# A change to a kernel

A Trainium2 kernel in Tile. Each change is traced through the code before it is run; then its result is given, and at the end why.

## The inputs

From the reference program:

~~~python
D_MODEL = 1024
BATCH = 1
SEQ = 256
DEPTH = 2
N_HEADS = 16
HEAD_DIM = D_MODEL // N_HEADS
CONV_WIDTH = 31
D_FF = ((8 * D_MODEL // 3) + 127) // 128 * 128
N_EXPERTS = 8
TOP_K = 2
Q_BLOCK = 128
EPS = 1e-6
N_A_LAYERS = (DEPTH + 1) // 2
N_B_LAYERS = DEPTH - N_A_LAYERS
N_DENSE = (DEPTH + 1) // 2
N_MOE = DEPTH // 2
FORGET_BIAS_MEAN = 2.0
N_MIXERS = 2
N_POOL_LAYERS = (DEPTH + 1) // 2
N_ATTN_LAYERS = DEPTH // 2
POOL_WINDOWS = (2, 4, 8, 16)
N_POOL_GROUPS = len(POOL_WINDOWS)
POOL_GC = D_MODEL // N_POOL_GROUPS
HEAD_DIM_2 = 64
N_HEADS_2 = D_MODEL // HEAD_DIM_2
N_KV_HEADS = 4
N_GROUPS = N_HEADS_2 // N_KV_HEADS
WINDOW = 128
BLOCK = 128
QKV_DIM = (N_HEADS_2 + 2 * N_KV_HEADS) * HEAD_DIM_2
D_FF_2 = 2816
CONV_W = 3
RMS_EPS = 1e-6
_drawn_inputs = setup_inputs
def setup_inputs(seed=0):
    out = dict(first_inputs(seed))
    for name, value in second_inputs(seed + 1).items():
        if name != "x":
            out[name + "_2"] = value
    return out
def setup_inputs(seed=0):
    import zlib
    import numpy as np
    out = dict(_drawn_inputs(seed))
    spreads = {}
    factors = {'pool_b_2': 2.817, 'attn_b_qkv_2': 4.136, 'ffn_conv_b_2': 3.291}
    for name, (base, spread) in spreads.items():
        noise = np.random.default_rng([zlib.crc32(name.encode()), seed]).standard_normal(out[name].shape)
        drawn = base * np.exp(spread * noise) if base else spread * noise
        out[name] = jnp.asarray(drawn.astype(out[name].dtype))
    for name, factor in factors.items():
        out[name] = (out[name] * factor).astype(out[name].dtype)
    return out
~~~

## The kernel

This version passes the check below. Parts that the changes do not touch are left out, as marked.

~~~python
import numpy as np
import concourse.bass as bass
import concourse.tile as tile
from concourse import mybir
F32 = mybir.dt.float32
F32R = mybir.dt.float32r
I32 = mybir.dt.int32
AF = mybir.ActivationFunctionType
ALU = mybir.AluOpType
AX = mybir.AxisListType
PSUM = bass.MemoryType.PSUM
P = 128
S = 256
D = 1024
NT = D // P
FF = 2816
NP_FF = FF // 256
EPS = 1e-6
NEG = -1.0e30
NE = 8
# ... lines 21 to 27 stand in the diff
CONST_A = [(n, 8) for n in VECS] + [
    ("cbin", 16), ("cwdw", 8 * TAPS), ("cbdw", 8), ("lng", 8), ("lnb", 8), ("cbo", 8),
    ("ident", 128), ("one", 128)]
CONST_B = [("pb", 8), ("psc", 8), ("bq", 8), ("bk", 2), ("bv", 256), ("sink", 16),
           ("fw0", 132), ("fb0", 44), ("fw1", 132), ("fb1", 44), ("bf", 1), ("rb", 8),
           ("wf", 128), ("rw", 64), ("triu", 128), ("strict", 128), ("cmask", 128),
           ("iota", 128), ("dist", 384), ("lt8", 64)]
def offsets(layout):
    off, n = {}, 0
    for name, w in layout:
        off[name] = (n, w)
        n += w
    return off, n
OFF_A, NA = offsets(CONST_A)
OFF_B, NB = offsets(CONST_B)
QPERM = [h for i in range(4) for h in (i, 4 + i)] + [h for i in range(4) for h in (8 + i, 12 + i)]
ATT1 = "q0 q1 s0 v00 v01 t0 s1 p0 q2 v10 t1 s2 p1 v11 q3 o0 t2 s3 p2 o1 o2:0123 t3 o2:45+ p3 o2:67+ o3".split()
ATT2 = "q0 q1 s0 v q2 t0 s1 p0 q3 t1 s2 p1 o0 t2 s3 p2 o1 o2:0123 t3 o2:45+ p3 o2:67+ o3".split()
def unit_plan():
    u = []
    for p in range(4):
        u.append(("conv", "colm", "conv_w_in", 1024 + 256 * p))
        u.append(("conv", "colm", "conv_w_in", 256 * p))
    for p in range(4):
        u.append(("conv", "row", "conv_w_out", 256 * p))
    def ffn(ph, gate, up, g0, u0, down):
        for p in range(NP_FF):
            u.append((ph, "col", gate, g0 + 256 * p))
            u.append((ph, "col", up, u0 + 256 * p))
            if p > 1:
                u.append((ph, "row", down, 256 * (p - 2)))
        for p in (NP_FF - 2, NP_FF - 1):
            u.append((ph, "row", down, 256 * p))
    ffn("ffn", "gate", "up", 0, 0, "down")
    for p in range(4):
        u.append(("att", "col", "w_kvf", 256 * p))
    for what in ATT1:
        if what[0] == "q":
            u.append(("att", "col", "w_q", 256 * int(what[1])))
        elif what[0] == "v":
            u.append(("att", "half", "w_kvf", (4 * int(what[2]), 1024 + 512 * int(what[1]))))
        elif what[0] == "o" and what[-1] != "+":
            u.append(("att", "row", "w_o", 256 * int(what[1])))
    for e in range(NE):
        for c in range(5):
            for w in ("mgate", "mup"):
                for k0 in (0, 4):
                    u.append(("moe", "half", (w, e), (k0, 512 * c)))
            for r in range(2):
                u.append(("moe", "row", ("mdown", e), 512 * c + 256 * r))
        u.append(("moe", "col", ("mgate", e), 2560))
        u.append(("moe", "col", ("mup", e), 2560))
        u.append(("moe", "row", ("mdown", e), 2560))
    u.append(("pool", "pool", "pool", 0))
    ffn("ffa", "in0", "in0", FF, 0, "out0")
    u.append(("at2", "col", "qkv", 1024))
    for what in ATT2:
        if what[0] == "q":
            u.append(("at2", "colq", "qkv", int(what[1])))
        elif what[0] == "v":
            u.append(("at2", "col", "qkv", 1280))
        elif what[0] == "o" and what[-1] != "+":
            u.append(("at2", "rowq", "o2", int(what[1])))
    ffn("ffb", "in1", "in1", FF, 0, "out1")
    return u
PLAN = unit_plan()
def moe_unit(e, c, part):
    return e * EXP_UNITS + 6 * c + part
def moe_order():
    seq = [(e, c) for e in range(NE) for c in range(6)]
    out = []
    for i, (e, c) in enumerate(seq):
        out += [moe_unit(e, c, q) for q in range(4 if c < 5 else 2)]
        if i:
            pe, pc = seq[i - 1]
            out += [moe_unit(pe, pc, q) for q in ((4, 5) if pc < 5 else (2,))]
    pe, pc = seq[-1]
    out += [moe_unit(pe, pc, 2)]
    return out
BAND = -1
def consumption(phases):
    order = []
    base = {}
    for i, (ph, *_r) in enumerate(PLAN):
        base.setdefault(ph, i)
    for ph in ("conv", "ffn", "att", "moe", "pool", "ffa", "at2", "ffb"):
        if ph not in phases:
            continue
        idx = [i for i, r in enumerate(PLAN) if r[0] == ph]
        if ph == "moe":
            order += [base["moe"] + k for k in moe_order()]
        elif ph == "pool":
# ... lines 120 to 123 left out
def pack_weights(I):
    src = {
        "conv_w_in": I["conv_w_in"][0], "conv_w_out": I["conv_w_out"][0],
        "gate": I["ffn_w_gate"][0], "up": I["ffn_w_up"][0], "down": I["ffn_w_down"][0],
# ... lines 128 to 138 left out
    for i, (_ph, kind, name, a) in enumerate(PLAN):
# ... lines 140 to 147 left out
        elif kind == "colm":
            dst.reshape(P, 2, 8, P)[...] = w[:, a:a + 256].reshape(8, P, 2, P).transpose(1, 2, 0, 3)
        elif kind == "colq":
            n = 256 * a
            dst.reshape(P, 8, 256)[...] = w[:, cols[n:n + 256]].reshape(8, P, 256).transpose(1, 0, 2)
        elif kind == "half":
            k0, n0 = a
            dst.reshape(P, 4, 512)[...] = \
                w[k0 * P:(k0 + 4) * P, n0:n0 + 512].reshape(4, P, 512).transpose(1, 0, 2)
        elif kind == "row":
            dst.reshape(P, 2, 1024)[...] = w[a:a + 256].reshape(2, P, 1024).transpose(1, 0, 2)
        elif kind == "rowq":
# ... lines 160 to 185 left out
def pack_consts(I):
# ... lines 187 to 194 left out
    c.update({
# ... lines 196 to 200 left out
        "cwdw": I["conv_w_dw"][0].reshape(TAPS, 8, P).transpose(2, 1, 0).reshape(P, 8 * TAPS),
        "cbdw": vec(I["conv_b_dw"][0]), "lng": vec(I["conv_ln_g"][0]), "lnb": vec(I["conv_ln_b"][0]),
# ... lines 203 to 217 left out
    I = {k: np.asarray(v) for k, v in I.items()}
# ... lines 219 to 221 left out
class Stream:
    def __init__(self, nc, pools, ws, band, order, native):
        self.nc, self.ws, self.band, self.order, self.native = nc, ws, band, order, native
        self.rawp, self.hp, self.lp = pools
        self.raw, self.hi, self.lo = {}, {}, {}
        self.nload = self.nh = self.nl = self.pos = 0
        self.beyond = set()
    def load(self, room=None):
# ... lines 230 to 234 left out
            t = self.rawp.tile([P, 2048], F32, name="raw")
        else:
            self.beyond.add(i)
# ... lines 238 to 241 left out
        self.raw[i] = t
# ... lines 243 to 245 left out
            self.raw[i] = self.rawp.tile([P, 2048], F32, name="raw")
# ... lines 247 to 254 left out
    def h(self, most=9):
        while most and self.nh < min(len(self.order), self.pos + HL_BUFS + 1):
            i = self.nh
            if i not in self.native:
                if i not in self.raw:
                    break
                most -= 1
                self.hi[i] = self.hp.tile([P, 2048], F32R, name="wh")
                self.nc.scalar.activation(out=self.hi[i], in_=self.raw[i], func=AF.Copy)
            self.nh += 1
    def l(self, most=9):
        while most and self.nl < min(self.nh, self.pos + HL_BUFS):
            i = self.nl
            if i not in self.native:
                most -= 1
                t = self.lp.tile([P, 2048], F32R, name="wl")
                self.nc.vector.tensor_tensor(out=t, in0=self.raw.pop(i), in1=self.hi[i].bitcast(F32),
                                             op=ALU.subtract)
# ... lines 273 to 277 left out
        return (self.raw[i], None) if i in self.native else (self.hi[i], self.lo[i])
# ... lines 279 to 296 left out
class Builder:
    def __init__(self, tc, A, phases, dump, ctx):
# ... lines 299 to 302 left out
        self.rawp = ep(tc.tile_pool(name="rawp", bufs=RAW_BUFS))
# ... lines 304 to 306 left out
        self.wk = ep(tc.tile_pool(name="wk", bufs=2))
        self.sm = ep(tc.tile_pool(name="sm", bufs=3))
        self.dram = ep(tc.tile_pool(name="dram", bufs=1, space=bass.MemoryType.DRAM))
        self.ps = ep(tc.tile_pool(name="ps", bufs=4, space=PSUM))
# ... lines 311 to 318 left out
        native = {i for i, o in enumerate(order) if o == BAND or PLAN[o][2] == "conv_w_in"}
        self.st = Stream(nc, (self.rawp, self.hp, self.lp), A["ws"], A["band"], order, native)
# ... lines 321 to 331 left out
    def c(self, name, i=0, n=None):
        if name in OFF_A:
            t, (o, w) = self.ca, OFF_A[name]
        else:
            t, (o, w) = self.cb, OFF_B[name]
        if n is None:
            return t[:, o:o + w]
        return t[:, o + i:o + i + n]
    def big(self, dt, name):
        return self.b8.tile([P, 2048], dt, name=name, tag="b8")
    def bank(self, tag, dt=F32):
        return self.ps.tile([P, 512], dt, name="ps_" + tag, tag=tag)
# ... lines 344 to 349 left out
    def unit_B(self, tag, xs):
        H, L = self.st.cur()
        ps = self.bank(tag)
# ... lines 353 to 362 left out
    def acc_new(self):
        return [self.bank("acc") for _ in range(4)]
    def unit_down(self, acc, acts, first, last, tiles=range(NT)):
        units = [self.st.cur(i) for i in range(len(acts))]
        for j in tiles:
            o = acc[j // 2][:, (j % 2) * S:(j % 2 + 1) * S]
            for i, (xh, xl) in enumerate(acts):
                H, L = units[i]
                for m in range(2):
                    w = slice(m * 1024 + j * P, m * 1024 + j * P + P)
                    a = slice(m * S, (m + 1) * S)
                    self.mm3(o, H[:, w], L[:, w], xh[:, a], xl[:, a],
                             first and i == 0 and m == 0 and j % 2 == 0, last and i == len(acts) - 1 and m == 1)
    def parts(self):
        t = self.wk.tile([P, 1024], F32R, name="parts", tag="y4", bufs=4)
        return t[:, 0:512], t[:, 512:1024]
    def split(self, src, h, l):
        self.nc.scalar.activation(out=h, in_=src, func=AF.Copy)
        self.nc.vector.tensor_tensor(out=l, in0=src, in1=h.bitcast(F32), op=ALU.subtract)
    def rows(self, t, b):
        return t[:, b * 512:(b + 1) * 512]
    def x2(self, b):
        return self.x[:, 2 * b:2 * b + 2, :].rearrange("p a s -> p (a s)")
    def sum_mm(self, ps, col, sq, b, first, last):
        for jj in range(2):
            for t in range(2):
                self.mm(ps[:, col + 2 * t:col + 2 * t + 2],
                        sq[:, jj * S + t * P:jj * S + t * P + P], self.one[:, 0:2],
                        first and b == 0 and jj == 0 and t == 0, last and b == 3 and jj == 1 and t == 1)
    def sums_pe(self, tiles):
        ps = self.bank("g")
# ... lines 394 to 396 left out
    def sums(self, total):
        ps = self.bank("g")
# ... lines 399 to 401 left out
    def plus(self, t, u):
        self.nc.vector.tensor_tensor(out=t, in0=t, in1=u, op=ALU.add)
# ... lines 404 to 410 left out
    def rstd(self, ss):
        v = self.sm.tile([P, 2], F32, name="v")
        self.nc.vector.tensor_scalar(v, ss, 1.0 / D, EPS, op0=ALU.mult, op1=ALU.add)
# ... lines 414 to 416 left out
    def rsqrt(self, v, n=2):
# ... lines 418 to 421 left out
        nc.vector.tensor_scalar(y.bitcast(I32), yi, -1, 0x5F3759DF, op0=ALU.mult, op1=ALU.add)
        for _ in range(3):
# ... lines 424 to 428 left out
            nc.vector.scalar_tensor_tensor(y2, b, 1.5, y, op0=ALU.add, op1=ALU.mult)
            y = y2
        return y
    def bcast(self, r, name="rb", tag="g"):
        return self.bcast_out(self.bcast_mm(r, tag), name)
    def bcast_mm(self, r, tag):
        ps = self.bank(tag)
# ... lines 436 to 438 left out
    def bcast_out(self, ps, name="rb"):
        rb = self.wk.tile([P, S], F32, name=name, tag="rb")
        self.nc.scalar.activation(out=rb, in_=ps[:, :S], func=AF.Copy)
        return rb
    def rb2(self, rb):
        return rb[:, None, :].to_broadcast([P, 2, S])
    def v2(self, t):
        return t.rearrange("p (a s) -> p a s", a=2)
    def square(self, b):
        sq = self.wk.tile([P, 512], F32, name="sq", tag="w1", bufs=4)
        self.nc.scalar.activation(out=sq, in_=self.x2(b), func=AF.Square)
        return sq
    def gained_h(self, b, gain, xs):
        for j in (2 * b, 2 * b + 1):
            self.nc.scalar.activation(out=xs[0][:, j * S:(j + 1) * S], in_=self.x[:, j, :], func=AF.Copy,
                                      scale=self.c(gain, j, 1))
    def gained_l(self, b, gain, xs):
        for j in (2 * b, 2 * b + 1):
            w = slice(j * S, (j + 1) * S)
            self.nc.vector.scalar_tensor_tensor(xs[1][:, w], self.x[:, j, :], self.c(gain, j, 1),
                                                xs[0][:, w].bitcast(F32), op0=ALU.mult, op1=ALU.subtract)
    def added(self, acc, bias=None):
        def upd(b):
            if bias is None:
                self.nc.vector.tensor_tensor(out=self.x2(b), in0=self.x2(b), in1=acc[b], op=ALU.add)
                return
            for j in (2 * b, 2 * b + 1):
                self.nc.vector.scalar_tensor_tensor(
                    self.x[:, j, :], acc[b][:, (j % 2) * S:(j % 2 + 1) * S],
                    self.c(bias, j, 1), self.x[:, j, :], op0=ALU.add, op1=ALU.add)
        return upd
    def residual(self, upd, gain):
        xs = (self.big(F32R, "xh"), self.big(F32R, "xl")) if gain else None
        sqs = []
        for b in range(4):
            if upd is not None:
                upd(b)
            if xs:
                self.gained_h(b, gain, xs)
                if b:
                    self.gained_l(b - 1, gain, xs)
            if b > 1:
                self.plus(sqs[0], sqs[b - 1])
            sqs.append(self.square(b))
        if xs:
            self.gained_l(3, gain, xs)
        total = self.fold(self.plus(sqs[0], sqs[3]))
        if xs:
            self.st.h()
            self.st.l(1)
        return xs, total
    def conv(self):
        nc, st = self.nc, self.st
        W = TAPS - 1 + S
        xg = self.big(F32, "xg")
        self.table(AF.Sigmoid)
        sqs = []
        for b in range(4):
            sqs.append(self.square(b))
            for j in (2 * b, 2 * b + 1):
                nc.vector.tensor_scalar(xg[:, j * S:(j + 1) * S], self.x[:, j, :], self.c("gm0", j, 1), None,
                                        op0=ALU.mult)
            if b:
                self.plus(sqs[0], sqs[b])
        r = self.stats(self.fold(sqs[0]))
        xr = self.big(F32, "xr")
        cc = self.big(F32, "cc")
        def product(ps, unit, m, x):
            for k in range(NT):
                w = m * 1024 + k * P
                self.mm(ps[:, m * S:(m + 1) * S], unit[:, w:w + P], x[:, k * S:(k + 1) * S], k == 0, k == NT - 1)
        def diag(p):
            out = []
            for k0 in range(0, PE_TAPS[p], 8):
                dg = self.big(F32, "dg")
                n = min(8, PE_TAPS[p] - k0)
                for m in range(2):
                    for k in range(n):
                        i = m * n + k
                        nc.scalar.activation(out=dg[:, i * P:(i + 1) * P], in_=self.ident, func=AF.Copy,
                                             scale=self.c("cwdw", (2 * p + m) * TAPS + k0 + k, 1))
                out.append((dg, k0, n))
            return out
        def taps_pe(p, dgs, up):
            ps = self.bank("acc")
            for dg, k0, n in dgs:
                for m in range(2):
                    for k in range(n):
                        i = m * n + k
                        self.mm(ps[:, m * S:(m + 1) * S], dg[:, i * P:(i + 1) * P],
                                up[:, m * W + k0 + k:m * W + k0 + k + S],
                                k0 + k + m == 0, k0 + k == PE_TAPS[p] - 1)
            return ps
        def out(p, m):
            return cc[:, (2 * p + m) * S:(2 * p + m + 1) * S]
        def glu(p, gps, aps, up, m):
            w = slice(m * S, (m + 1) * S)
            t = self.wk.tile([P, S], F32, name="gs")
            g, a = gps[:, w], aps[:, w]
            if p == 0:
                nc.vector.tensor_tensor(out=t, in0=g, in1=rb, op=ALU.mult)
                a = self.wk.tile([P, S], F32, name="us")
                nc.vector.tensor_tensor(out=a, in0=aps[:, w], in1=rb, op=ALU.mult)
                g = t
# ... lines 543 to 556 stand in the diff
            up = self.wk.tile([P, 2 * W], F32, name="up", tag="w1", bufs=4)
            for m in range(2):
                nc.gpsimd.memset(up[:, m * W:m * W + TAPS - 1], 0.0)
            return up
        def token_sums(ps, col, tile, start, stop):
            for jj in range(2):
                for t in range(2):
                    self.mm(ps[:, col + 2 * t:col + 2 * t + 2], tile[:, jj * S + t * P:jj * S + t * P + P],
                            self.one[:, 0:2], start and jj + t == 0, stop and jj + t == 2)
# ... lines 566 to 572 stand in the diff
        for p in range(4):
            dg = diag(p)
# ... lines 575 to 603 stand in the diff
            st.adv()
            lin = st.cur()[0]
# ... lines 606 to 636 stand in the diff
            token_sums(ss, 4, sq[b], b == 0, False)
# ... lines 638 to 643 stand in the diff
        d = self.sm.tile([P, 2], F32, name="dmu")
        nc.vector.tensor_scalar(d, ss[:, 0:4:2], 1.0 / D, None, op0=ALU.mult)
        v = self.sm.tile([P, 2], F32, name="v")
        nc.vector.tensor_scalar(v, ss[:, 4:8:2], 1.0 / D, EPS, op0=ALU.mult, op1=ALU.add)
        d2 = self.sm.tile([P, 2], F32, name="dmu2")
        nc.vector.scalar_tensor_tensor(d2, d, -1.0, d, op0=ALU.mult, op1=ALU.mult)
        nc.vector.tensor_tensor(out=v, in0=v, in1=d2, op=ALU.add)
        r = self.rsqrt(v)
        rb = self.bcast(r)
        nc.vector.tensor_tensor(out=d, in0=d, in1=r, op=ALU.mult)
        drb = self.bcast(d)
        sh, sl = self.big(F32R, "sh"), self.big(F32R, "sl")
        for b in range(4):
            nc.vector.tensor_tensor(out=self.v2(self.rows(cc, b)), in0=self.v2(self.rows(cc, b)),
                                    in1=self.rb2(rb), op=ALU.mult)
            nc.vector.tensor_tensor(out=self.v2(self.rows(cc, b)), in0=self.v2(self.rows(cc, b)),
                                    in1=self.rb2(drb), op=ALU.subtract)
            for j in (2 * b, 2 * b + 1):
                o = cc[:, j * S:(j + 1) * S]
                nc.scalar.activation(out=o, in_=o, func=AF.Silu, scale=self.c("lng", j, 1),
                                     bias=self.c("lnb", j, 1))
            nc.scalar.activation(out=self.rows(sh, b), in_=self.rows(cc, b), func=AF.Copy)
            if b < 2:
                st.l(1)
            nc.vector.tensor_tensor(out=self.rows(sl, b), in0=self.rows(cc, b),
                                    in1=self.rows(sh, b).bitcast(F32), op=ALU.subtract)
        st.h()
        st.l()
        acc = self.acc_new()
        for p in range(2):
            self.unit_down(acc, [(self.rows(sh, p), self.rows(sl, p))], p == 0, False)
            st.done()
        self.unit_down(acc, [(self.rows(sh, p), self.rows(sl, p)) for p in (2, 3)], False, True)
        st.adv()
        st.adv()
        return acc
    def ffn(self, xs, total, conv=None):
        nc, st = self.nc, self.st
        acc = None
        prev = None
        rb = None
        def scaled(ps, name):
            t = self.wk.tile([P, 512], F32, name=name)
            nc.vector.tensor_tensor(out=self.v2(t), in0=self.v2(ps), in1=self.rb2(rb), op=ALU.mult)
            st.h()
            st.l()
            return t
        def convolved(ps, tile0, name):
            W = S + 2
            up = self.wk.tile([P, 2 * W], F32, name="cu", tag="w1", bufs=4)
            u3 = up.rearrange("p (a w) -> p a w", a=2)
            nc.gpsimd.memset(u3[:, :, 0:2], 0.0)
            nc.vector.tensor_tensor(out=u3[:, :, 2:W], in0=self.v2(ps), in1=self.rb2(rb), op=ALU.mult)
            o = self.wk.tile([P, 512], F32, name=name)
            for m in range(2):
                nc.scalar.activation(out=o[:, m * S:(m + 1) * S], in_=up[:, m * W:m * W + S], func=AF.Identity,
                                     scale=self.c(f"fw{conv}", 3 * (tile0 + m), 1),
                                     bias=self.c(f"fb{conv}", tile0 + m, 1))
            st.h()
            st.l()
            for k in (1, 2):
                for m in range(2):
                    q = o[:, m * S:(m + 1) * S]
                    nc.vector.scalar_tensor_tensor(q, up[:, m * W + k:m * W + k + S],
                                                   self.c(f"fw{conv}", 3 * (tile0 + m) + k, 1), q,
                                                   op0=ALU.mult, op1=ALU.add)
            return o
        def gate_out(p, gps):
            t = scaled(gps, "gs") if conv is None else convolved(gps, 22 + 2 * p, "gs")
            sg = self.wk.tile([P, 512], F32, name="sg")
            nc.scalar.activation(out=sg, in_=t, func=AF.Silu)
            return sg
        pend = []
        for p in range(NP_FF):
            gps = self.unit_B("g", xs)
            st.adv()
            if p:
                sg = gate_out(p, gps)
                ups = self.unit_B("g", xs)
            else:
# ... lines 724 to 726 left out
                rb = self.bcast(r)
                sg = gate_out(p, gps)
            st.adv()
            u = scaled(ups, "us") if conv is None else convolved(ups, 2 * p, "us")
            nc.vector.tensor_tensor(out=u, in0=u, in1=sg, op=ALU.mult)
            ah, al = self.parts()
            nc.scalar.activation(out=ah, in_=u, func=AF.Copy)
            if len(pend) == 2:
                if acc is None:
                    acc = self.acc_new()
                self.unit_down(acc, [pend.pop(0)], p == 2, False)
                st.adv()
                st.h()
            nc.vector.tensor_tensor(out=al, in0=u, in1=ah.bitcast(F32), op=ALU.subtract)
            st.l()
            pend.append((ah, al))
        self.unit_down(acc, pend, False, True)
        st.adv()
        st.adv()
        return acc
    def unit_A(self, ps, xs, t, k0, nk, n, first, last):
        H, L = self.st.cur()
        for k in range(nk):
            a = slice((k0 + k) * S + t * P, (k0 + k) * S + t * P + P)
            w = slice(k * n, (k + 1) * n)
            self.mm3(ps, xs[0][:, a], xs[1][:, a], H[:, w], L[:, w], first and k == 0, last and k == nk - 1)
    def scaled_rows(self, ps, dst, rb):
        self.nc.vector.tensor_tensor(out=self.v2(dst), in0=self.v2(ps), in1=self.rb2(rb), op=ALU.mult)
    def gates_f(self, xs, rb, wfh, wfl):
        nc = self.nc
        ps = self.bank("g")
# ... lines 758 to 761 left out
        z = self.wk.tile([16, S], F32, name="fz", tag="w1", bufs=4)
        nc.vector.tensor_tensor(out=z, in0=ps[:16, :S], in1=rb[:16, :], op=ALU.mult)
        nc.vector.tensor_scalar(z, z, self.c("bf")[:16, :], None, op0=ALU.add)
        e = self.wk.tile([16, S], F32, name="fe", tag="w1", bufs=4)
        nc.scalar.activation(out=e, in_=z, func=AF.Abs)
        nc.scalar.activation(out=e, in_=e, func=AF.Exp, scale=-1.0)
        nc.scalar.activation(out=e, in_=e, func=AF.Ln, bias=1.0)
        nc.vector.scalar_tensor_tensor(z, z, 0.0, e, op0=ALU.min, op1=ALU.subtract)
        return z
    def gates_cum_a(self, lt):
        nc = self.nc
        ps = self.bank("g")
# ... lines 774 to 778 left out
    def gates_cum_b(self, ls):
        nc = self.nc
        tri = self.c("triu")
        ps = self.bank("g")
# ... lines 783 to 789 left out
        pt = self.bank("g")
# ... lines 791 to 793 left out
        ct = self.wk.tile([16, S], F32, name="ct", tag="w1", bufs=4)
# ... lines 795 to 798 left out
    def gates_rows(self, dram, pair):
        t = self.wk.tile([P, 512], F32, name="ck", tag=("us", "sg")[pair % 2])
# ... lines 801 to 803 left out
    def att_scores(self, q, qo, kt, ko, g, begin, sinks=None):
        out, prev = [], None
        for i in range(4):
            half = slice(64 * (i % 2), 64 * (i % 2) + 64)
            ps = self.bank("g")
# ... lines 809 to 817 left out
            out.append(s)
        self.softmax_norm(*prev)
        return out
    def softmax_exp(self, s, nm, sink):
        nc = self.nc
        d = self.sm.tile([P, 2], F32, name="den", bufs=4)
        for t in range(2):
            w = slice(0, P) if t == 0 else slice(P, 384)
            nc.scalar.activation(out=s[:, w], in_=s[:, w], func=AF.Exp, bias=nm[:, t:t + 1],
                                 accum_out=d[:, t:t + 1])
        es = None
        if sink is not None:
            es = self.sm.tile([P, 2], F32, name="es", bufs=4)
            nc.scalar.activation(out=es, in_=nm, func=AF.Exp, bias=sink)
        return d, es
    def softmax_norm(self, s, ds):
        nc = self.nc
        d, es = ds
        if es is not None:
            nc.vector.tensor_tensor(out=d, in0=d, in1=es, op=ALU.add)
# ... lines 838 to 842 left out
    def att_transpose(self, s, pt, tag):
        nc = self.nc
        ps = self.bank(tag)
# ... lines 846 to 848 left out
        nc.scalar.activation(out=pt, in_=ps[:, 0:384], func=AF.Copy)
    def att_values(self, pts, v, vo):
        ps = self.bank("g")
# ... lines 852 to 859 left out
    def att1(self, upd):
        nc, st = self.nc, self.st
# ... lines 862 to 864 left out
        nc.scalar.activation(out=self.identr, in_=self.ident, func=AF.Copy)
        nc.scalar.activation(out=self.cmaskr, in_=self.c("cmask"), func=AF.Copy)
# ... lines 867 to 872 left out
        for p in range(4):
            pss.append(self.unit_B("g", kv))
# ... lines 875 to 879 left out
            if p == 1:
                rb = self.bcast(r)
                self.scaled_rows(pss[0], self.rows(kt, 0), rb)
# ... lines 883 to 886 left out
            self.scaled_rows(pss[p], self.rows(kt, p), rb)
# ... lines 888 to 897 left out
        def v_unit(c, half):
            if half == 0:
                vps[c] = [self.bank("acc") for _ in range(2)]
# ... lines 901 to 903 left out
            if half == 1:
                for t in range(2):
                    nc.scalar.activation(out=v3[:, t, 512 * c:512 * c + 512], in_=vps[c][t], func=AF.Copy,
                                         scale=r[:, t:t + 1])
        def q_unit(g):
            ps = self.unit_B("g", mx)
            st.adv()
            q = self.wk.tile([P, 512], F32, name="gs")
            nc.vector.scalar_tensor_tensor(self.v2(q), self.v2(ps), HEAD_SCALE, self.rb2(rb),
                                           op0=ALU.mult, op1=ALU.mult)
            return q
        def begin(h, ps):
            for c0 in (0, S):
                self.mm(ps[:, c0:c0 + P], self.identr, self.cmaskr, False, True)
            s = self.wk.tile([P, 384], F32, name="s", tag="w1", bufs=4)
# ... lines 919 to 921 left out
            for t in range(2):
                w = slice(0, P) if t == 0 else slice(P, 384)
                nc.vector.scalar_tensor_tensor(s[:, w], ps[:, w], cq[:, 16 * t + h:16 * t + h + 1],
                                               c[:, o:o + P + t * P], op0=ALU.add, op1=ALU.subtract)
# ... lines 926 to 936 left out
    def att_core(self, order, q_unit, v_unit, scores, values):
        st = self.st
        q, ss, pts, os, acc = {}, {}, {}, {}, None
        for n, what in enumerate(order):
# ... lines 941 to 947 left out
            elif what[0] == "v":
# ... lines 949 to 952 left out
            elif what[0] == "s":
                ss[g] = scores(g, q.pop(g))
            elif what[0] == "t":
                pts[g] = []
                for i in range(4):
                    if i % 2 == 0:
                        pair = self.wk.tile([P, 768], F32, name="pt", tag="y4", bufs=4)
                    pt = pair[:, 384 * (i % 2):384 * (i % 2) + 384]
                    self.att_transpose(ss[g][i], pt, "acc" if acc is None else "g")
                    pts[g].append(pt)
# ... lines 963 to 965 left out
            elif what[0] == "p":
                os[g] = self.att_values(pts.pop(g), *values(g))
            else:
                if acc is None:
                    acc = self.acc_new()
                tiles = [int(c) for c in what[3:].rstrip("+")] or range(NT)
                self.unit_down(acc, [os[g]], g == 0, g == 3, tiles)
# ... lines 973 to 978 left out
        return acc
    def router(self, upd, gather_start):
# ... lines 981 to 985 left out
        lps = self.bank("g")
        hps = {}
        sqs = []
        def products(b):
            for j in (2 * b, 2 * b + 1):
# ... lines 991 to 993 left out
                for t in range(2):
                    if j % 4 == 0:
                        hps[t, j // 4] = self.bank("acc" if j else "g")
                    a = slice(j * S + t * P, j * S + t * P + P)
                    nc.tensor.transpose(hps[t, j // 4][:, (j % 4) * P:(j % 4 + 1) * P], xg[:, a], self.ident)
        for b in range(4):
            if upd is not None:
                upd(b)
            sqs.append(self.square(b))
            for j in (2 * b, 2 * b + 1):
                o = xg[:, j * S:(j + 1) * S]
                if j % 2:
                    nc.scalar.activation(out=o, in_=self.x[:, j, :], func=AF.Copy, scale=self.c("gf1", j, 1))
# ... lines 1007 to 1018 left out
        for t in range(2):
            nc.vector.scalar_tensor_tensor(lg[:, 8 * t:8 * t + 8], lps[:, 8 * t:8 * t + 8], r[:, t:t + 1],
                                           self.c("rb"), op0=ALU.mult, op1=ALU.add)
        for q in range(2):
            for t in range(2):
                w = slice(1024 * t + 512 * q, 1024 * t + 512 * q + 512)
                nc.scalar.activation(out=hh[:, w], in_=hps[t, q], func=AF.Copy, scale=r[:, t:t + 1])
        def low():
            for q in range(2):
                for t in range(2):
                    w = slice(1024 * t + 512 * q, 1024 * t + 512 * q + 512)
                    nc.vector.scalar_tensor_tensor(hl[:, w], hps[t, q], r[:, t:t + 1], hh[:, w].bitcast(F32),
                                                   op0=ALU.mult, op1=ALU.subtract)
# ... lines 1032 to 1048 left out
        for t in range(2):
            nc.vector.tensor_tensor(out=c1[t], in0=c1[t], in1=c2[t], op=ALU.add)
        for t in range(2):
            nc.vector.tensor_reduce(out=rank[t], in_=m8(c1[t]), op=ALU.add, axis=AX.X)
        for t in range(2):
            nc.vector.tensor_scalar(sel[:, 8 * t:8 * t + 8], rank[t], 1.5, None, op0=ALU.is_lt)
        pps = self.bank("g")
# ... lines 1056 to 1061 left out
        cps = self.bank("g")
        self.mm(cps[:, 0:8], self.one, sel[:, 0:8], True, False)
        self.mm(cps[:, 0:8], self.one, sel[:, 8:16], False, True)
# ... lines 1065 to 1069 left out
        nc.vector.tensor_copy(out=cnt[:, 0:8], in_=cps[:, 0:8])
        nc.vector.tensor_reduce(out=cnt[:, 8:9], in_=cps[:, 0:8], op=ALU.max, axis=AX.X)
        self.cnt = cnt
        def gates():
            for t in range(2):
# ... lines 1075 to 1078 left out
                nc.scalar.activation(out=ex, in_=l, func=AF.Exp, bias=nm)
# ... lines 1080 to 1086 left out
    def moe(self, upd):
        nc, st = self.nc, self.st
        iota = self.c("iota")
        xg = {}
        def gather_start(p, sel, pos):
            m = self.wk.tile([P, 512], F32R, name="selm", tag="us")
# ... lines 1093 to 1098 left out
        def gather_step(p, b, which=(0, 1)):
            m = xg[p][2]
            for i in which:
                h = (hh, hl)[i]
                ps = self.bank("acc")
# ... lines 1104 to 1108 left out
                nc.scalar.activation(out=self.rows(xg[p][i], b), in_=ps, func=AF.Copy)
        def gates_pos(e):
            sg = self.wk.tile([P, S], F32, name="sgt", tag="w1", bufs=4)
            for t in range(2):
                c = 8 * t + e
                nc.vector.tensor_scalar(sg[:, t * P:(t + 1) * P], iota, pos[:, c:c + 1], gate[:, c:c + 1],
                                        op0=ALU.is_equal, op1=ALU.mult)
            return sg
        def gates_T(sg):
            ps = self.bank("acc")
            for t in range(2):
                nc.tensor.transpose(ps[:, t * P:(t + 1) * P], sg[:, t * P:(t + 1) * P], self.ident)
            o = self.wk.tile([P, S], F32, name="sgT", tag="rb")
            nc.scalar.activation(out=o, in_=ps[:, :S], func=AF.Copy)
            return o
        def scatter_step(y, sgT, b):
            ps = self.bank("acc")
# ... lines 1126 to 1128 left out
            nc.vector.tensor_tensor(out=self.x2(b), in0=self.x2(b), in1=ps, op=ALU.add)
# ... lines 1130 to 1155 left out
        nc.vector.tensor_scalar(self.pos2, pos, -float(P), None, op0=ALU.add)
# ... lines 1157 to 1160 left out
        todo = []
        def down(ah, al, e, c, ahead=True):
            nonlocal yps
            if c == 0:
                yps = [self.bank("acc") for _ in range(2)]
            nm = 4 if c < 5 else 2
            for u in range(nm // 2):
                H, L = st.cur()
                for mm in range(2):
# ... lines 1170 to 1172 left out
                    last = c == 5 and m == nm - 1
                    for q in range(2):
                        w = slice(mm * 1024 + q * 512, mm * 1024 + q * 512 + 512)
                        self.mm3(yps[q], ah[:, a], al[:, a], H[:, w], L[:, w], first, last)
# ... lines 1177 to 1180 left out
            if c == 5:
                y = self.wk.tile([P, 1024], F32, name="y", tag="y4", bufs=4)
                for q in range(2):
                    nc.scalar.activation(out=y[:, 512 * q:512 * q + 512], in_=yps[q], func=AF.Copy)
                todo.append((y, sgT[e]))
        def transposed(a, n):
            ps = self.bank("acc")
# ... lines 1188 to 1193 left out
        for i, (e, c) in enumerate(seq):
            n = 512 if c < 5 else 256
            xh, xl, _m = xg[e // 2]
            gps = self.bank("g")
            unit_rows(gps, xh, xl, e, n, c == 5)
            g = self.wk.tile([P, 512], F32, name="gs")
# ... lines 1200 to 1203 left out
            while todo:
                scatter(*todo.pop())
# ... lines 1206 to 1216 left out
            ups = self.bank("g")
            unit_rows(ups, xh, xl, e, n, c == 5)
            a = self.wk.tile([P, 512], F32, name="sg")
# ... lines 1220 to 1230 left out
        y, w = todo.pop()
        return lambda b: scatter_step(y, w, b)
    def overflow(self, hh, hl, sel, gate, pos):
# ... lines 1234 to 1238 left out
        def expert(e):
            m = self.wk.tile([P, S], F32R, name="selm", tag="us")
            sg = self.wk.tile([P, S], F32, name="sgt", tag="w1", bufs=4)
            for t in range(2):
# ... lines 1243 to 1245 left out
                nc.vector.tensor_scalar(sg[:, t * P:(t + 1) * P], iota, pc, gate[:, bass.ds(e + 8 * t, 1)],
                                        op0=ALU.is_equal, op1=ALU.mult)
            xg = self.wk.tile([P, 1024], F32, name="xg2", tag="y4", bufs=4)
            for q in range(2):
                ps = self.bank("acc")
# ... lines 1251 to 1259 left out
            ps = self.bank("acc")
            for t in range(2):
                nc.tensor.transpose(ps[:, t * P:(t + 1) * P], sg[:, t * P:(t + 1) * P], self.ident)
            sgT = self.wk.tile([P, S], F32, name="sgT", tag="rb")
            nc.vector.tensor_copy(out=sgT, in_=ps[:, :S])
            yps = [self.bank("acc") for _ in range(2)]
# ... lines 1266 to 1270 left out
            for c in range(6):
# ... lines 1272 to 1274 left out
                for which in range(2):
                    ps = self.bank("g")
# ... lines 1277 to 1283 left out
                    res.append(ps)
                g = self.wk.tile([P, 512], F32, name="gs")
                nc.scalar.activation(out=g[:, :n], in_=res[0][:, :n], func=AF.Silu)
                nc.vector.tensor_tensor(out=g[:, :n], in0=res[1][:, :n], in1=g[:, :n], op=ALU.mult)
                ps = self.bank("g")
                for k in range(n // P):
                    nc.tensor.transpose(ps[:, k * P:(k + 1) * P], g[:, k * P:(k + 1) * P], self.ident)
                a = self.wk.tile([P, 512], F32, name="sg")
# ... lines 1292 to 1299 left out
            y = self.wk.tile([P, 1024], F32, name="y", tag="y4", bufs=4)
            for q in range(2):
                nc.vector.tensor_copy(out=y[:, 512 * q:512 * q + 512], in_=yps[q])
            for b in range(4):
                ps = self.bank("g")
# ... lines 1305 to 1307 left out
                nc.vector.tensor_tensor(out=self.x2(b), in0=self.x2(b), in1=ps, op=ALU.add)
# ... lines 1309 to 1323 left out
    def pool(self, upd0):
        nc, st = self.nc, self.st
# ... lines 1326 to 1330 left out
        ss = self.bank("acc")
# ... lines 1332 to 1338 left out
        def mixed(b):
            ps = self.bank("g")
# ... lines 1341 to 1345 left out
            zps.append(ps)
        st.h(1)
        for b in range(4):
# ... lines 1349 to 1352 left out
            sqs.append(self.square(b))
            for j in (2 * b, 2 * b + 1):
                w, g = slice(j * S, (j + 1) * S), self.gg[:, j:j + 1]
                nc.scalar.activation(out=xh[:, w], in_=self.x[:, j, :], func=AF.Copy, scale=g)
                nc.vector.scalar_tensor_tensor(xl[:, w], self.x[:, j, :], g, xh[:, w].bitcast(F32),
                                               op0=ALU.mult, op1=ALU.subtract)
            for j in (2 * b, 2 * b + 1):
                nc.scalar.activation(out=self.x[:, j, :], in_=self.x[:, j, :], func=AF.Copy,
                                     scale=self.c("gfin", j, 1))
# ... lines 1362 to 1367 left out
        nc.vector.tensor_scalar(v[:, 0:2], ss[:, 0:4:2], 1.0 / D, EPS, op0=ALU.mult, op1=ALU.add)
        nc.vector.tensor_scalar(v[:, 2:4], ss[:, 1:4:2], 1.0 / D, None, op0=ALU.mult)
        nc.vector.scalar_tensor_tensor(v[:, 2:4], v[:, 0:2], EPS, v[:, 2:4], op0=ALU.mult, op1=ALU.add)
# ... lines 1371 to 1374 left out
        rps = self.bcast_mm(r, "acc")
        for b in range(4):
            for t in range(2):
# ... lines 1378 to 1380 left out
                else:
                    nc.scalar.activation(out=o, in_=i, func=AF.Copy, scale=r[:, 2 + t:3 + t])
            ps = self.bank("acc")
# ... lines 1384 to 1388 left out
            outs.append(ps)
# ... lines 1390 to 1393 left out
        def normed(b):
            nc.vector.tensor_tensor(out=self.x[:, 2 * b:2 * b + 2, :], in0=self.x[:, 2 * b:2 * b + 2, :],
                                    in1=self.rb2(rb1), op=ALU.mult)
            for m in range(2):
                j = 2 * b + m
                nc.scalar.activation(out=self.x[:, j, :], in_=self.x[:, j, :], func=AF.Identity,
                                     bias=self.pbs[:, j:j + 1])
        def upd(b):
            for m in range(2):
                j = 2 * b + m
                nc.vector.scalar_tensor_tensor(self.x[:, j, :], outs[b][:, m * S:(m + 1) * S],
                                               self.c("psc", j, 1), self.x[:, j, :], op0=ALU.mult, op1=ALU.add)
# ... lines 1406 to 1410 left out
    def att2(self, upd):
        nc, st = self.nc, self.st
# ... lines 1413 to 1418 left out
        ps = self.unit_B("g", xs)
# ... lines 1420 to 1423 left out
        def bcast():
            rb.append(self.bcast(r))
            self.scaled_rows(ps, kt[:, 0:512], rb[0])
            for m in range(2):
                o = kt[:, m * S:(m + 1) * S]
                nc.scalar.activation(out=o, in_=o, func=AF.Identity, bias=self.c("bk", m, 1))
        def v_unit():
            ps = self.bank("g")
# ... lines 1432 to 1434 left out
            for t in range(2):
                nc.vector.scalar_tensor_tensor(v3[:, t, :], ps[:, t * S:(t + 1) * S], r[:, t:t + 1], self.c("bv"),
                                               op0=ALU.mult, op1=ALU.add)
        def q_unit(u):
            ps = self.unit_B("g", xs)
            if u == 0:
                bcast()
            st.adv()
            q = self.wk.tile([P, 512], F32, name="gs")
            self.scaled_rows(ps, q, rb[0])
            for m in range(2):
                o = q[:, m * S:(m + 1) * S]
                nc.scalar.activation(out=o, in_=o, func=AF.Identity, bias=bq8[:, 2 * u + m:2 * u + m + 1],
                                     scale=HEAD_SCALE)
# ... lines 1449 to 1451 left out
        def begin(i, ps):
            h = QPERM[i]
            slope = 2.0 ** (-8.0 / 16 * (h + 1))
            s = self.wk.tile([P, 384], F32, name="s", tag="w1", bufs=4)
            nc.vector.scalar_tensor_tensor(s, dist, -slope, ps[:, 0:384], op0=ALU.mult, op1=ALU.add)
# ... lines 1457 to 1466 left out
    def final(self, upd):
        nc = self.nc
        _, sqs = self.residual(upd, None)
        rb = self.bcast(self.stats(sqs))
        for b in range(4):
            o = self.wk.tile([P, 512], F32, name="us")
# ... lines 1473 to 1478 left out
        st, ph = self.st, self.phases
# ... lines 1480 to 1505 left out
def kernel(**inputs):
# ... lines 1507 to 1518 left out
    return np.ascontiguousarray(y.transpose(2, 1, 0)).reshape(1, S, D)
~~~

## The check

Each version is built for the chip and then run in the instruction-level simulator with its race detector on. The run must end, and the outputs must be finite and agree with the reference within bounds. A version can fail by a data race, a semaphore race, a deadlock, NaN or inf, wrong values, a read of memory that it has not written, or a refusal by the build. The simulator fills memory that was never written with NaN and refuses most reads of bytes that still belong to an earlier tile. Tile gives a tile its slot at its first write; tiles of one tag take their slots in the order in which the code first writes them, while other ready work may be reordered; a deadlock over slots is found when the kernel is built.

## Change 1, to the kernel above

~~~diff
--- before.py
+++ after.py
@@ -21,7 +21,8 @@
 EXP_UNITS = 33
 TAPS = 31
 HEAD_SCALE = 0.125
-PE_TAPS = (8, 8, 8, 14)
+PE_TAPS = (0, 3, 4, 9)
+ACT_TAPS = (7, 12, 12, 12)
 RAW_BUFS = 5
 HL_BUFS = 3
 VECS = ["gm0", "gf0", "gkv", "gm1", "gf1", "gfin", "hm0", "hf0", "hm1", "hf1", "hfin"]
@@ -543,14 +544,27 @@
             nc.scalar.activation(out=t, in_=g, func=AF.Sigmoid, bias=self.c("cbin", 8 + 2 * p + m, 1))
             nc.vector.scalar_tensor_tensor(up[:, m * W + TAPS - 1:(m + 1) * W], a, self.c("cbin", 2 * p + m, 1), t,
                                            op0=ALU.add, op1=ALU.mult)
-        def tap_last(p, up, m):
-            k = TAPS - 1
-            nc.scalar.activation(out=out(p, m), in_=up[:, m * W + k:m * W + k + S], func=AF.Identity,
-                                 scale=self.c("cwdw", (2 * p + m) * TAPS + k, 1), bias=self.c("cbdw", 2 * p + m, 1))
-        def tap(p, up, m, k):
-            nc.vector.scalar_tensor_tensor(out(p, m), up[:, m * W + k:m * W + k + S],
-                                           self.c("cwdw", (2 * p + m) * TAPS + k, 1), out(p, m),
-                                           op0=ALU.mult, op1=ALU.add)
+        def taps_act(p, up):
+            for i in range(ACT_TAPS[p]):
+                k = PE_TAPS[p] + i
+                d = self.rows(cc, p) if i == 0 else self.wk.tile([P, 512], F32, name="pr", tag=("sg", "us")[i % 2])
+                for m in range(2):
+                    w = self.c("cwdw", (2 * p + m) * TAPS + k, 1)
+                    o, u = d[:, m * S:(m + 1) * S], up[:, m * W + k:m * W + k + S]
+                    if i == 0:
+                        nc.scalar.activation(out=o, in_=u, func=AF.Identity, scale=w,
+                                             bias=self.c("cbdw", 2 * p + m, 1))
+                    else:
+                        nc.scalar.activation(out=o, in_=u, func=AF.Copy, scale=w)
+                if i:
+                    nc.gpsimd.tensor_tensor(out=self.rows(cc, p), in0=self.rows(cc, p), in1=d, op=ALU.add)
+        def tap(p, acc, up, m, k):
+            o, u = acc[:, m * S:(m + 1) * S], up[:, m * W + k:m * W + k + S]
+            w = self.c("cwdw", (2 * p + m) * TAPS + k, 1)
+            if k == PE_TAPS[p] + ACT_TAPS[p]:
+                nc.vector.tensor_scalar(o, u, w, None, op0=ALU.mult)
+            else:
+                nc.vector.scalar_tensor_tensor(o, u, w, o, op0=ALU.mult, op1=ALU.add)
         def taps_add(p, ps):
             nc.vector.tensor_tensor(out=self.rows(cc, p), in0=self.rows(cc, p), in1=ps, op=ALU.add)
         def padded():
@@ -566,7 +580,7 @@
         sq = {}
         def centred(b):
             nc.vector.tensor_tensor(out=self.v2(self.rows(cc, b)), in0=self.v2(self.rows(cc, b)),
-                                    in1=self.rb2(mub), op=ALU.subtract)
+                                    in1=self.rb2(mub[0]), op=ALU.subtract)
             sq[b] = self.wk.tile([P, 512], F32, name="csq", tag="y4", bufs=4)
             nc.scalar.activation(out=sq[b], in_=self.rows(cc, b), func=AF.Square)
         prev = None
@@ -575,29 +589,31 @@
             gps, aps = self.bank("g"), self.bank("g")
             gate = st.cur()[0]
             up = padded()
+            k0 = PE_TAPS[p] + ACT_TAPS[p]
             if p == 0:
                 lin = st.cur(1)[0]
                 product(gps, gate, 0, xg)
                 rb = self.bcast(r)
                 product(aps, lin, 0, xg)
                 glu(p, gps, aps, up, 0)
-                tap_last(p, up, 0)
                 for b in range(4):
                     nc.vector.tensor_tensor(out=self.v2(self.rows(xr, b)), in0=self.v2(self.rows(xg, b)),
                                             in1=self.rb2(rb), op=ALU.mult)
-                for k in range(PE_TAPS[0], PE_TAPS[0] + 12):
-                    tap(p, up, 0, k)
+                dacc = self.bank("acc")
+                for k in range(k0, k0 + 12):
+                    tap(p, dacc, up, 0, k)
                 product(gps, gate, 1, xg)
                 st.adv()
                 product(aps, lin, 1, xg)
                 st.adv()
                 glu(p, gps, aps, up, 1)
-                tap_last(p, up, 1)
-                for k in range(PE_TAPS[0], TAPS - 1):
-                    if k + 12 < TAPS - 1:
-                        tap(p, up, 0, k + 12)
-                    tap(p, up, 1, k)
+                taps_act(p, up)
+                for k in range(k0, TAPS):
+                    if k + 12 < TAPS:
+                        tap(p, dacc, up, 0, k + 12)
+                    tap(p, dacc, up, 1, k)
                 prev = (p, dg, up)
+                pacc = dacc
                 continue
             for m in range(2):
                 product(gps, gate, m, xr)
@@ -606,31 +622,37 @@
             for m in range(2):
                 product(aps, lin, m, xr)
             st.adv()
-            if p == 3:
-                mps = self.bank("acc")
-                for b in range(2):
-                    token_sums(mps, 0, self.rows(cc, b), b == 0, b == 1)
             for m in range(2):
                 glu(p, gps, aps, up, m)
             cps = taps_pe(*prev)
             prev = (p, dg, up)
-            for m in range(2):
-                tap_last(p, up, m)
-            st.h()
-            if p == 3:
+            last, pacc = pacc, self.bank("acc")
+            taps_act(p, up)
+            todo = {}
+            if p == 1:
+                todo[2] = lambda: taps_add(0, last)
+            elif p == 2:
+                st.h()
+                todo[3] = lambda: taps_add(1, last)
+                todo[5] = lambda: taps_add(1, cps)
+            else:
+                mps = self.bank("acc")
+                for b in range(2):
+                    token_sums(mps, 0, self.rows(cc, b), b == 0, b == 1)
                 mean = self.sm.tile([P, 2], F32, name="mu")
-                nc.vector.tensor_scalar(mean, mps[:, 0:4:2], 2.0 / D, None, op0=ALU.mult)
-                mub = self.bcast(mean, "mub")
                 lps = taps_pe(*prev)
-            for k in range(PE_TAPS[p], TAPS - 1):
+                todo[1] = lambda: nc.vector.tensor_scalar(mean, mps[:, 0:4:2], 2.0 / D, None, op0=ALU.mult)
+                todo[2] = lambda: taps_add(2, cps)
+                todo[4] = lambda: taps_add(2, last)
+                mub = []
+                todo[3] = lambda: mub.append(self.bcast(mean, "mub"))
+                for b, i in ((0, 5), (1, 6), (2, 8)):
+                    todo[i] = lambda b=b: centred(b)
+            for i, k in enumerate(range(k0, TAPS)):
                 for m in range(2):
-                    tap(p, up, m, k)
-                if k == TAPS - 8:
-                    taps_add(p - 1, cps)
-                    if p == 3:
-                        centred(2)
-                if p == 3 and k in (TAPS - 12, TAPS - 10):
-                    centred((k - TAPS + 12) // 2)
+                    tap(p, pacc, up, m, k)
+                if i in todo:
+                    todo[i]()
         self.table(AF.Silu)
         ss = self.bank("acc")
         for b in range(2):
@@ -638,6 +660,7 @@
         token_sums(ss, 0, self.rows(cc, 2), False, False)
         token_sums(ss, 4, sq[2], False, False)
         taps_add(3, lps)
+        taps_add(3, pacc)
         centred(3)
         token_sums(ss, 0, self.rows(cc, 3), False, True)
         token_sums(ss, 4, sq[3], False, True)
~~~

### Trace

1. The hunks, in order.
- Hunk 1: `PE_TAPS` becomes (0, 3, 4, 9); new `ACT_TAPS` (7, 12, 12, 12). Touches `diag`, `taps_pe`, tag "b8".
- Hunk 2: `taps_act` replaces `tap_last`: ScalarE writes `cc` rows or "pr" tiles (tags "sg", "us", pool `wk`, bufs 2), GpSimd adds them into `cc`. `tap` now accumulates into `acc`.
- Hunk 3: `centred` reads `mub[0]`.
- Hunk 4: p=0 gets `k0` and a PSUM tile `dacc` of tag "acc"; taps run up to `TAPS`; `pacc = dacc`.
- Hunk 5: `mps` moves below the taps; a new "acc" bank per trip; `st.h()` only at p=2; deferred work in `todo`.
- Hunk 6: `taps_add(3, pacc)`.

2. Does every tap k=0..30 reach `cc` once? `k0` = 7, 15, 16, 21.
- p=0: PE none, ACT 0..6, DVE 7..30. For m=0, `range(7, 19)` gives 7..18, then `k + 12 < 31` gives 19..30. For m=1, 7..30. `dacc` is added by `todo[2]` at p=1.
- p=1: PE 0..2, ACT 3..14, DVE 15..30 (i=0..15). Added at p=2 by `todo[3]` (`last`) and `todo[5]` (`cps`).
- p=2: PE 0..3, ACT 4..15, DVE 16..30 (i=0..14). Added at p=3 by `todo[2]` and `todo[4]`.
- p=3: PE 0..8, ACT 9..20, DVE 21..30 (i=0..9). Added by `taps_add(3, lps)` and `taps_add(3, pacc)`.
The bias enters once, at `i == 0`. Every `todo` key lies inside its loop range. Coverage is complete.

3. First writes and operands. `tap` with `k == PE_TAPS[p] + ACT_TAPS[p]` overwrites through `tensor_scalar`, and each half starts at `k0`, so no unwritten PSUM is read. Later taps have one PSUM tensor input, `o`, and write fp32. The Trainium skill, PSUM — Partial Sum Buffer, allows VectorE one PSUM tensor input and 4-byte writes. `cc` rows p are first written by `taps_act` at i=0, ahead of the GpSimd adds. Those adds use `cc` and `d`, both SBUF. At p=0, `taps_act` follows both `glu` calls. The widest `up` read ends at m*W+30+256 = (m+1)*286, inside the tile.

4. The empty PE group. `diag(0)` runs `range(0, 0, 8)` and returns `[]`. At p=1, `cps = taps_pe(*prev)` calls `self.bank("acc")`, issues no matmul, and no `todo` at p=1 reads it. A slot is given at first write, so this tile holds none. What the builder does with an untouched tile's release is not in the printed lines. For p=3, `diag` gives (k0=0, n=8) and (k0=8, n=1); column `i*P` reaches at most 2048. `k0 + k + m == 0` is the only start flag, so half m=1 finds its bits cleared and overwrites.

5. Order of the p=3 extras. `token_sums(mps, ...)` reads rows 0 and 1, finished at p=1 i=2 and p=2 i=5. `mean` is written at i=1, read by `bcast` at i=3, which fills `mub[0]` before `centred(0)` at i=5. `centred(2)` at i=8 follows the adds at i=2 and i=4. The lambdas run inside their own trip, so `last` and `cps` are the intended tiles. Values hold.

6. Do four "acc" slots suffice? First writes in code order, with last readers:
- A0 `dacc`: written p=0; read p=1 i=2.
- A1 `pacc` p=1: written i=0; read p=2 i=3.
- C1 `cps` p=2: read p=2 i=5.
- A2 `pacc` p=2: read p=3 i=4.
- C2 `cps` p=3: read p=3 i=2.
- `mps`: read p=3 i=1.
- `lps`: read after the loop.
- A3 `pacc` p=3: `last, pacc = pacc, self.bank("acc")` stands above `mps`, but the first write is `tap` at i=0, below `mps` and `lps`.
- `ss`: after the loop.
Through p=2: A0, A1, C1, A2 are four tiles, and A0 frees early. Nothing exceeds four.

7. Trip p=3 by hand. A1 and C1 were released in p=2. A2 holds slot one. `taps_pe` for C2 takes slot two, `token_sums` for `mps` slot three, `lps = taps_pe(*prev)` slot four. The tap at i=0 then writes A3, the fifth tile. In written order, the earliest release is `mps` at i=1, behind that tap on VectorE. Under strict program order this would be a cycle. Is there one in the data dependences?

8. Test of that suspicion. A3 needs a release of A2, C2, `mps` or `lps`. The last reader of `mps` is `tensor_scalar(mean, mps[:, 0:4:2], ...)`. It needs the `token_sums` matmuls, which need rows 0 and 1 of `cc`, and a slot of tag "mu" in `sm`. It writes an SBUF tile and touches neither A3 nor any later "acc" tile. `taps_add(2, cps)` needs C2 and rows 2 of `cc` after the GpSimd adds of p=2; it writes `cc`, not a new tile. `taps_add(2, last)` needs the same. The check states that tiles of one tag keep their write order while other ready work may be reordered. These three instructions are such work: any of them can be placed ahead of the blocked tap and frees a slot. The strict-order reading in step 7 does not apply, and the fifth tile gets its bank.

9. After the loop. `ss` is first written after A3. A2, C2 and `mps` are released by i=4, leaving `lps`, A3 and `ss`: three tiles. `token_sums(ss, 0, rows 3)` follows both adds and `centred(3)`. The first two `ss` sums are `token_sums(ss, 4, sq[b], b == 0, False)`. `ss` may reuse a bank written by VectorE; its first matmul's start flag is `b == 0`, and VectorE writes leave the written-bits alone.

10. Other tags. "pr" alternates: odd i "us", even i "sg", two slots each, released by the GpSimd add that follows. `glu` at p=0 takes [P, S] "us" tiles before `taps_act`, released by its own `scalar_tensor_tensor`. Both tags are already sized [P, 512] in `ffn`, so SBUF does not grow. Tag "g": `bcast(mean)` at i=3 follows `gps` and `aps` of p=3, released by `glu`. Tag "rb": `rb` and `mub`, two slots. Tag "w1": `up` of p=1 and p=2 lives until `taps_pe` in p+1. Tag "b8": one `dg` fewer at p=0.

11. Races and the stream. ScalarE, GpSimd and VectorE all update `cc`; each access is a traced tile access, so Tile orders them, GpSimd after GpSimd included. The VectorE taps write banks that no other engine touches meanwhile. The removed `st.h()` calls at p=1 and p=3 only prefetch; `st.h()` and `st.l()` stand before `unit_down`, and `h` advances `nh` up to `pos + HL_BUFS + 1`. Lines 273 to 296 of `Stream` are left out.

12. Weighing. Values, first writes and operands close. The riskiest new access is the first write of A3, a fifth "acc" tile with four slots taken. It is closed by `todo[1]`, the read of `mps`, which has no dependence on A3 and can be moved ahead. A build-time deadlock remains the main residual risk, the untouched `cps` a smaller one. The forecast is a pass.

Verdict before the run: it passes the check (chance of passing: 64 in 100).

### Result

The version deadlocked.

~~~text
DeadlockException: Deadlock detected!
Tile raw_844 (needed by I-845, InstDMACopy from kernel.py::242) is waiting for a slot of tag 'raw' (without tag= or offset=, a tile's tag is its name) of pool 'rawp' (bufs=5); all of that tag's slots are held by raw_340, raw_459, raw_477, raw_616, raw_634.
Tile ps_acc_651 (needed by I-727, InstTensorScalarPtr from kernel.py::565) is waiting for a slot of tag 'acc' of pool 'ps' (bufs=4); all of that tag's slots are held by ps_acc_492, ps_acc_642, ps_acc_698, ps_acc_708.
If the tiles on a line above must be live at the same time, raise bufs= for their tag or give some of them another tag.
  line 1538, in kernel: with _tile.TileContext(nc) as tc:
~~~

## Trying a fix

Step 7 found it: `ps_acc_651` is A3, asked for by the tap at i=0 (I-727). `ps_acc_492`, `ps_acc_642`, `ps_acc_698` and `ps_acc_708` are A2, C2, `mps` and `lps`. Step 8's reordering did not happen. The read of `mps` must precede that tap; `raw_844` likely only follows.

~~~diff
--- before.py
+++ after.py
@@ -641,6 +641,6 @@
                     token_sums(mps, 0, self.rows(cc, b), b == 0, b == 1)
                 mean = self.sm.tile([P, 2], F32, name="mu")
+                nc.vector.tensor_scalar(mean, mps[:, 0:4:2], 2.0 / D, None, op0=ALU.mult)
                 lps = taps_pe(*prev)
-                todo[1] = lambda: nc.vector.tensor_scalar(mean, mps[:, 0:4:2], 2.0 / D, None, op0=ALU.mult)
                 todo[2] = lambda: taps_add(2, cps)
                 todo[4] = lambda: taps_add(2, last)
~~~

With `mean` computed before the loop, `mps` is released before A3 is first written, so A2, C2, `lps` and A3 fill exactly four slots. `ss` comes after A2 and C2 are read. Rows 0 and 1 of `cc` are complete by p=2, so the value is unchanged. `mean` merely lives until `bcast` at i=3. The remaining risks are a second wait on tag 'raw', whose loader lines are left out, and a fault that the build had not reached. A pass is likely. Chance of passing: 86 in 100.

The patched version passed the check.

The run confirms that reading `mps` before the first tap ends the deadlock, and the `raw` wait, whose reading rested partly on left-out lines, went with it; the patched version was not run on a chip. The patch cures the fault for the check. "The read of `mps` must precede that tap" is too strong: one tile fewer in the tag would also serve. The taps at i=0 and i=1 no longer come before `mean`.

## Why change 1 failed

A full tag admits a fifth tile only after the last use of one that holds a slot. Here every such use was a VectorE instruction written behind the waiting tap. The messages bear out that Tile moved none of them ahead. Before the change the VectorE taps accumulated in the SBUF tile `cc`, so only `mps`, `cps` and `lps` needed "acc" banks at p=3.

On a chip. The build stops while the instructions are being ordered, so no program exists and nothing reaches a chip.

The trace in hindsight. Step 7 counted the five tiles and found the cycle: "the earliest release is `mps` at i=1, behind that tap on VectorE." Step 8 dismissed it: "any of them can be placed ahead of the blocked tap and frees a slot." That took reordering for granted, past an instruction waiting for a slot on the same engine. The printed code has no release on another engine, so this should have ranked as the first fault. Step 8's "the fifth tile gets its bank" and step 12's "It is closed by `todo[1]`" are false for the failing version, and step 9 describes a state that it never reached. Step 4's claim that the empty `cps` of p=1 holds no slot stood up: the patched version keeps that tile and passes.

To carry over. When a change adds a long-lived tile to a pool tag, count the live tiles at each first write against `bufs`. If the tag is full, the engine is held to the written order (as under `tc.manual_schedule()`), and every release either is written later on the same engine as the waiting write or depends on that write, expect a slot deadlock and do not rely on reordering.
